# A change to a kernel

A Trainium2 kernel in raw Bass. Each change is traced through the code before it is run; then its result is given, and at the end why.

## The inputs

From the reference program:

~~~python
D_MODEL = 1024
BATCH = 1
SEQ = 512
DEPTH = 2
MIX_WIDTH = D_MODEL
GDN_HEADS = 4
GDN_DK = D_MODEL // 8
GDN_DV = D_MODEL // 8
GDN_CONV = 4
GDN_CHUNK = 64
GDN_QK = GDN_HEADS * GDN_DK
GDN_V = GDN_HEADS * GDN_DV
SC_WIDTH = D_MODEL // 4
SC_CONV = 3
DIFF_HEADS = 4
DIFF_DV = D_MODEL // 16
DIFF_DQK = DIFF_DV // 2
DIFF_QK = DIFF_HEADS * 2 * DIFF_DQK
DIFF_V = DIFF_HEADS * DIFF_DV
ATTN_BLOCK = 128
REL_BUCKETS = 32
REL_MAX_DIST = 128
PEER_HEADS = 8
PEER_KEYS = 128
PEER_EXPERTS = PEER_KEYS * PEER_KEYS
PEER_TOPK = 16
PEER_DKEY = D_MODEL // 4
PEER_BLOCK = 128
EPS = 1e-6
IN_SPLITS = (GDN_QK, GDN_QK, GDN_V, GDN_V, GDN_HEADS, GDN_HEADS,
             SC_WIDTH, SC_WIDTH, SC_WIDTH,
             DIFF_QK, DIFF_QK, DIFF_V)
IN_WIDTH = 2 * GDN_QK + 2 * GDN_V + 2 * GDN_HEADS + 3 * SC_WIDTH + 2 * DIFF_QK + DIFF_V
kernel_name = 'hybrid_gdn_shortconv_diffattn_peer'
_drawn_inputs = setup_inputs
def setup_inputs(seed: int = 0) -> dict:
    key = jax.random.key(seed)
    ks = jax.random.split(key, 20)
    f32 = jnp.float32
    def nrm(k, shape, scale):
        return jax.random.normal(k, shape, f32) * scale
    dt = jnp.exp(jax.random.uniform(ks[6], (DEPTH, GDN_HEADS), f32, math.log(1e-3), math.log(1e-1)))
    return {
        'x': nrm(ks[0], (BATCH, SEQ, D_MODEL), 1.0),
        'rel_bias': nrm(ks[1], (REL_BUCKETS, DIFF_HEADS), 0.5),
        'attn_norm': 1.0 + nrm(ks[2], (DEPTH, D_MODEL), 0.02),
        'w_in': nrm(ks[3], (DEPTH, D_MODEL, IN_WIDTH), D_MODEL ** -0.5),
        'gdn_conv': nrm(ks[4], (DEPTH, GDN_CONV, 2 * GDN_QK + GDN_V), GDN_CONV ** -0.5),
        'gdn_a_log': jnp.log(jax.random.uniform(ks[5], (DEPTH, GDN_HEADS), f32, 1.0, 16.0)),
        'gdn_dt_bias': dt + jnp.log(-jnp.expm1(-dt)),
        'gdn_out_norm': 1.0 + nrm(ks[7], (DEPTH, GDN_DV), 0.02),
        'sc_conv': nrm(ks[8], (DEPTH, SC_CONV, SC_WIDTH), SC_CONV ** -0.5),
        'diff_q_norm': 1.0 + nrm(ks[9], (DEPTH, DIFF_DQK), 0.02),
        'diff_k_norm': 1.0 + nrm(ks[10], (DEPTH, DIFF_DQK), 0.02),
        'diff_lambda': nrm(ks[11], (DEPTH, 4, DIFF_DQK), 0.1),
        'diff_subln': 1.0 + nrm(ks[12], (DEPTH, DIFF_DV), 0.02),
        'w_out': nrm(ks[13], (DEPTH, MIX_WIDTH, D_MODEL), MIX_WIDTH ** -0.5),
        'ffn_norm': 1.0 + nrm(ks[14], (DEPTH, D_MODEL), 0.02),
        'peer_wq': nrm(ks[15], (DEPTH, D_MODEL, PEER_HEADS * PEER_DKEY), D_MODEL ** -0.5),
        'peer_keys': nrm(ks[16], (DEPTH, PEER_HEADS, 2, PEER_KEYS, PEER_DKEY // 2), (PEER_DKEY // 2) ** -0.5),
        'peer_u': nrm(ks[17], (DEPTH, PEER_EXPERTS, D_MODEL), D_MODEL ** -0.5),
        'peer_v': nrm(ks[18], (DEPTH, PEER_EXPERTS, D_MODEL), 0.25),
    }
def setup_inputs(seed=0):
    import zlib
    import numpy as np
    out = dict(_drawn_inputs(seed))
    spreads = {}
    factors = {'gdn_out_norm': 3.085, 'diff_q_norm': 3.234, 'diff_k_norm': 3.213, 'diff_subln': 3.407}
    for name, (base, spread) in spreads.items():
        noise = np.random.default_rng([zlib.crc32(name.encode()), seed]).standard_normal(out[name].shape)
        drawn = base * np.exp(spread * noise) if base else spread * noise
        out[name] = jnp.asarray(drawn.astype(out[name].dtype))
    for name, factor in factors.items():
        out[name] = (out[name] * factor).astype(out[name].dtype)
    return out
~~~

## The kernel

This version passes the check below. Parts that the changes do not touch are left out, as marked.

~~~python
import math
from contextlib import ExitStack
import concourse.bass as bass
import numpy as np
from concourse import mybir
P = 128
D = 1024
SEQ = 512
DEPTH = 2
TILES = SEQ // P
PAIRS = DEPTH * TILES
KC = D // P
# ... lines 13 to 16 left out
IN_W = 3592
C_Z, C_B, C_A, C_SC, C_DQ, C_DV = 1536, 2048, 2052, 2056, 2824, 3336
BLK = IN_W // 8
BUCKETS = 32
# ... lines 21 to 23 left out
GW = 1024
STRIP = 896
# ... lines 26 to 33 left out
SLOTS = 16
LEVELS = 7
WSLOTS = 4
W_ITEMS = 28
PG, PA, P_CW, P_SW, P_ON, P_QG, P_SUB, P_NA, P_DT, P_LAM, P_OFF = 0, 1024, 1032, 1080, 1086, 1214, 1278, 1342, 1346, 1350, 1351
P_W = 1352
PROJ = {"solo": (["nT0", "nT1"] + [f"pj{b}" for b in range(4)], [f"pj{b}" for b in range(4, 8)]),
        "lead": (["nT0", "nT1", "kT0", "kT1"] + [f"{n}{b}" for b in range(4) for n in ("pj", "pk")], [f"{n}{b}" for b in range(4, 8) for n in ("pj", "pk")]),
        "follow": ([], [])}
MIXERS = (["sT0", "sT1", "gcum", "grow"]
          + ["cN0", "cN1", "cN2", "qhT", "khT", "kbT", "kk", "qk", "qgT", "X0"]
          + [f"{n}{m}" for m in range(1, LEVELS - 1) for n in ("X", "D", "DT")] + ["dT", "X6", "DT6"]
          + ["wT", "vn", "oo", "sn", "lg00", "lg01", "yT"]
          + [n for h in range(1, 4) for n in (f"lg{h}0", f"lg{h}1", f"aT{h-1}", f"pv{h-1}")] + ["aT3", "pv3", "zT"]
# ... lines 48 to 56 stand in the diff
    "follow": "n0:LUUUUUUV pj0:UUUU pj1:UUUU pj2:UUUU pj3:UUUU xT:UUV pj4:UU pj5:UUV pj6:UU pj7:UUV conv:UUV cN:UUV kbT:UUV "
              "X0:UUV L1:UUUV L2:UU L3:UUV L4:UU L5:UUV L6:UUU vn:UUUUUUU sn:UUUV y:GSH at1:CUUUU at2:UUUUUVV at3:UUUUUVV pv3:UUUUUVV op0:UUUUUUUUUV op1:UUUUUU nm:UU "
              "wq0:UUUUUUU wq1:UUUUUUU wq2:UUUUUUU wq3:UUUUUUUV " + SELECT,
    None: "end:L" + "UUUUUV" * 12 + "UUUUGUUUUSHUUUUC" + "UUUUV" * 14 + "GVVC" + "V" * NV}
def sequence(plan, first=False):
    out, row, n = [], 0, dict.fromkeys("ULHGCS", 0)
    n["V"] = EARLY
    for part in plan.split():
        where, kinds = part.split(":")
        for kind in kinds:
            if not (first and kind == "V" and n["V"] < NV):
                out.append((where, kind, n[kind], row))
                row += {"U": 1, "V": UNIT}.get(kind, 0)
            n[kind] += 1
    assert n["U"] == K and n["V"] in (2 * NV + EARLY, 3 * NV) and [n[k] for k in "LHGCS"] == [1, 1, 2, 2, 1] and row % SLOTS == 0
# ... lines 72 to 91 stand in the diff
          diff_k_norm, diff_lambda, diff_subln, w_out, ffn_norm, peer_wq, peer_keys, peer_u, peer_v,
          bucket_onehot, out, strip_scr, keys_scr, par_scr, proj_scr):
    f32, i32, u32 = mybir.dt.float32, mybir.dt.int32, mybir.dt.uint32
    ALU = mybir.AluOpType
# ... lines 96 to 98 left out
    with ctx:
# ... lines 100 to 103 left out
        hbuf = sb("hbuf", TILES * D)
        ring = sb("ring", SLOTS * D)
# ... lines 106 to 108 left out
        nT = sb("nT", D)
        n2A = sb("n2A", D)
        proj, projB = sb("proj", IN_W), sb("projB", IN_W)
# ... lines 112 to 129 left out
        ar = sb("arena", 5672)
        work = [ctx.enter_context(nc.psum_tensor(f"work{b}", [P, 512], f32)) for b in range(BANKS)]
        accs = ctx.enter_context(nc.psum_tensor("accs", [P, D], f32))
        n2U = ctx.enter_context(nc.psum_tensor("n2U", [P, D], f32))
        acc = [accs[:, 512 * c:512 * c + 512] for c in range(2)]
        idle = acc + [n2U[:, 512 * c:512 * c + 512] for c in range(2)]
        step_names = ["var_ready", "sd_ready", "h_copied", "ssq_ready",
# ... lines 137 to 141 left out
        late_names = ["dve_chain", "normed", "par_loaded", "keys_loaded", "gates_arg", "gates_exp", "gelu_ready", "coef_ready"]
# ... lines 143 to 148 left out
        S = Turn([{n: sem(f"{n}_{p}") for n in late_names} for p in range(2)], {n: sem(n) for n in step_names})
        full = Turn([[sem(f"bank_full{b}_{p}") for b in range(BANKS)] for p in range(2)])
        free = Turn([[sem(f"bank_free{b}_{p}") for b in range(BANKS)] for p in range(2)])
        TURN = {"solo": 0, "lead": 0, "follow": 1, None: 0}
# ... lines 153 to 157 left out
        row_in = [sem(f"row{r}") for r in range(SLOTS)]
        usedU, usedV, idx_ready, idxR_ready, blocks_ready = sem("usedU"), sem("usedV"), sem("idx_ready"), sem("idxR_ready"), sem("blocks_ready")
        wrow = [sem(f"weights{i}") for i in range(WSLOTS)]
# ... lines 161 to 166 left out
        pro_strip, pro_gain, pro_taps, pro_rest = sem("pro_strip"), sem("pro_gain"), sem("pro_taps"), sem("pro_rest")
# ... lines 168 to 177 left out
        conv_x, conv_y, sT, xs, tapv = ar[:, 0:1572], ar[:, 1572:3108], ar[:, 3108:3876], ar[:, 3876:4136], ar[:, 4136:5672]
        sq, kb, qhT, khT, kbT, qgT = ar[:, 0:1024], ar[:, 1024:1536], ar[:, 1536:2048], ar[:, 2048:2560], ar[:, 2560:3072], ar[:, 3072:3584]
        et, lt, xm, mxa = ar[:, 3584:4096], ar[:, 4096:4608], ar[:, 4608:5120], ar[:, 5120:5632]
        mxb, tm = ar[:, 0:512], ar[:, 512:1024]
        ttm = proj[:, 0:512]
        gbc, nwT, vnew, osb = proj[:, 0:512], kbT, xm, mxa
        qn, kn, vb = proj[:, 0:512], proj[:, 512:1024], proj[:, 1024:1536]
        nTk = ar[:, 3108:4132]
# ... lines 186 to 192 stand in the diff
        ssq, var, sd, rstd = small[:, 0:16], small[:, 16:32], small[:, 32:48], small[:, 48:64]
        beta, xa, g, ga1, ga2 = small[:, 64:68], small[:, 68:72], small[:, 72:76], small[:, 76:80], small[:, 80:84]
        gc, gl, eg, egl, ed, gdif = small[:, 84:88], small[:, 88:92], small[:, 92:96], small[:, 96:100], small[:, 100:104], small[:, 104:108]
        lmax, lneg, lsum, lrec = small[:, 108:116], small[:, 116:124], small[:, 124:132], small[:, 132:140]
        lcoef, ccur, gsum = small[:, 140:144], small[:, 144:145], small[:, 146:154]
        grec, coff = small[:, 154:162], small[:, 162:163]
        w_in_d = w_in.rearrange("l (k p) n -> l p k n", p=P)
        w_out_d = w_out.rearrange("l (k p) n -> l p k n", p=P)
        wq_d = peer_wq.rearrange("l (k p) n -> l p k n", p=P)
        uT = peer_u.rearrange("l e d -> (l e) d")
        vT = peer_v.rearrange("l e d -> (l e) d")
        def wslot(i, n):
            s = (i % WSLOTS) * 2048
# ... lines 206 to 212 stand in the diff
            step(PAIRS, None, True)
        def items_before(t, mode):
            if mode == "solo":
                return W_ITEMS * t
            both = 2 * W_ITEMS - FIRST_ITEM["follow"]
            return both // 2 * (t - int(mode == "follow")) + (2 * W_ITEMS - both) + (W_ITEMS if mode == "follow" else 0)
        mode = ["solo"]
        def raw():
            return projB if mode[0] == "follow" else proj
        def par_of(l):
            return (par[:], par1)[l]
        def order(a, first):
            return ORDER["first" if first else a]
# ... lines 226 to 233 left out
        def row_count(t, row, first):
            return 16 * (row // SLOTS + 1 + (0 if first else 2 * K // SLOTS * (t - 1) - UNIT * (NV - EARLY) // SLOTS))
# ... lines 236 to 239 left out
        def _(sp):
            h3, x3 = hbuf[:].rearrange("p (t d) -> p t d", t=TILES), x[0].rearrange("(t p) d -> p t d", p=P)
# ... lines 242 to 245 left out
            def tables():
# ... lines 247 to 250 left out
                for h in range(4):
                    src = strip_scr[h].rearrange("p n -> (p n)")[127:127 + P * (GW - 1)].rearrange("(p n) -> p n", n=GW - 1)[:, 0:STRIP]
                    sp.dma_start(strip[:, h * STRIP:(h + 1) * STRIP], src).then_inc(pro_strip, 16)
                sp.wait_ge(pro_done, 1)
                sp.wait_ge(pro_ffn, 32)
                sp.dma_start(par_scr[1], par1).then_inc(pro_scr, 16)
                sp.wait_ge(pro_keyT, 8)
# ... lines 258 to 264 stand in the diff
                    if first and i == 20:
# ... lines 266 to 273 stand in the diff
                        src, n, half, b = wq_d, 512, i % 2, (i - 20) // 2
# ... lines 275 to 281 stand in the diff
            out_d = out[0].rearrange("(t p) d -> p t d", p=P)
            sp.wait_ge(out_ready, 1)
            sp.dma_start(out_d[:, 0:TILES - 1], h3[:, 0:TILES - 1]).then_inc(out_done, 16)
            sp.wait_ge(out_ready, 2)
            sp.dma_start(out_d[:, TILES - 1:TILES], h3[:, TILES - 1:TILES]).then_inc(out_done, 16)
            sp.wait_ge(out_done, 32)
        @block.gpsimd
        def _(pool):
# ... lines 290 to 309 left out
            for l in range(DEPTH):
                if l:
                    pool.dma_start(par_of(l)[:, PA:PA + KC], attn_norm[l].rearrange("(k p) -> p k", p=P), allow_slow_non_contiguous=True).then_inc(pro_misc, 16)
                for d, src in ((P_ON, gdn_out_norm[l]), (P_QG, diff_q_norm[l]), (P_QG + 32, diff_k_norm[l]), (P_SUB, diff_subln[l]),
                               (P_NA, gdn_a_log[l]), (P_DT, gdn_dt_bias[l])):
                    w = src.shape[0]
                    pool.dma_start(par_of(l)[:, d:d + w], src.partition_broadcast(P)).then_inc(pro_misc, 16)
# ... lines 317 to 321 left out
            for l in range(DEPTH):
                pool.dma_start(par_of(l)[:, PG:PG + D], ffn_norm[l].partition_broadcast(P)).then_inc(pro_ffn, 16)
            def slot_free(t, first, row, before, seen):
                if row >= SLOTS:
                    tt, (kind, n) = t, before[row - SLOTS]
                elif first:
                    return
                else:
                    tt, (kind, n) = t - 1, LAST[row]
                if seen.get((kind, row < SLOTS), -1) >= n:
                    return
                seen[kind, row < SLOTS] = n
                if kind == "U":
# ... lines 335 to 338 left out
            def gather(table, idx, row):
                s = row % SLOTS
                nc.gpsimd.indirect_dma_start(ring[:, s * D:(s + 1) * D], None, table, bass.IndirectOffsetOnAxis(ap=idx, axis=0)).then_inc(row_in[s], 16)
            def step(t, a, gathered, first=False):
                if not gathered:
                    return
                before, seen = rows_of(order(a, first)), {}
                for _, kind, n, row in order(a, first):
                    if kind == "U":
                        if n % HALF == 0:
                            pool.wait_ge(idx_ready, 2 * t - 1 + n // HALF)
                            pool.sem_inc(drained_tick, 1)
                        slot_free(t, first, row, before, seen)
                        gather(uT, idxU[:, n:n + 1], row)
                    if kind == "V":
                        if n == EARLY or n % NV == 0:
                            pool.wait_ge(idxR_ready, 2 * (t - 1) + n // NV)
                            pool.sem_inc(drained_tick, 1)
                        for r in range(UNIT):
                            slot_free(t, first, row + r, before, seen)
                            kk = UNIT * unit_of(n) + r
                            gather(vT, idxR[:, kk:kk + 1], row + r)
            schedule(pool, step)
        @block.scalar
        def _(act):
            now = [0]
            def filled(name):
                b, o = BANK[mode[0]][name]
                if name in PRODUCTS[mode[0]]:
                    act.wait_ge(w_used, items_before(now[0], mode[0]) + PRODUCTS[mode[0]][name] - FIRST_ITEM[mode[0]] + 2)
                else:
                    act.wait_ge(full[b], FULL[mode[0]][name])
                return work[b]
            def empty(name, dst, cols, scale=None, src=None):
                w = filled(name)
                s = w[:, 0:cols] if src is None else src(w)
                kw = {} if scale is None else {"scale": scale}
                nc.scalar.activation(dst, s, ACT.Copy, **kw).then_inc(free[BANK[mode[0]][name][0]], 1)
            def got(name, dst):
                empty(name, dst, 512)
            def got_normed(name, dst, i):
                w = filled(name)
                for k in range(4):
                    ins = nc.scalar.activation(dst[:, P * k:P * k + P], w[:, P * k:P * k + P], ACT.Copy, scale=par[:, PA + 4 * i + k:PA + 4 * i + k + 1])
                ins.then_inc(free[BANK[mode[0]][name][0]], 1)
            roots = [0]
            def root(n):
                roots[0] += 1
                act.wait_ge(S["var_ready"], roots[0])
                nc.scalar.activation(sd[:, 0:n], var[:, 0:n], ACT.Sqrt).then_inc(S["sd_ready"], 1)
# ... lines 389 to 392 left out
                    act.wait_ge(S["coef_ready"], q // NV)
                for r in range(UNIT):
                    d, kk = UNIT * (q % WBUFS) + r, UNIT * unit_of(q) + r
                    nc.scalar.activation(wv[:, d * QUARTER:(d + 1) * QUARTER], stack[:], ACT.Copy, scale=coefR[:, kk:kk + 1]).then_inc(blocks_ready, 1)
# ... lines 397 to 407 stand in the diff
                    root(1)
                mix("n1")
                if lead:
                    act.wait_ge(S["h_copied"], 2)
                    nc.scalar.activation(proj[:, 2048:3072], n2A[:], ACT.Square, accum_out=ssq[:, 0:1]).then_inc(S["ssq_ready"], 1)
                    root(1)
                if not follow:
                    for i in range(2):
                        got_normed(f"nT{i}", nT[:, 512 * i:512 * i + 512], i)
                if lead:
                    for i in range(2):
                        got_normed(f"kT{i}", nTk[:, 512 * i:512 * i + 512], i)
                def proj_out(b):
                    mix(f"pj{b}")
                    if follow:
                        return
                    empty(f"pj{b}", proj[:, b * BLK:(b + 1) * BLK], BLK)
                    if lead:
                        empty(f"pk{b}", projB[:, b * BLK:(b + 1) * BLK], BLK)
                for b in range(4):
                    proj_out(b)
                for i in range(3):
                    empty(f"xT{i}", v3(conv_x, 12, 131)[:, 4 * i:4 * i + 4, 3:131], 512, src=lambda w: v3(w[:], 4, P))
                mix("xT")
# ... lines 432 to 444 left out
                empty("sT1", sT[:, 512:768], 256)
                mix("conv")
                empty("gcum", small[:, 84:92], 8)
# ... lines 448 to 453 left out
                for i in range(3):
                    got(f"cN{i}", proj[:, 512 * i:512 * i + 512])
                mix("cN")
                root(8)
                mix("kbT")
                got("qhT", qhT)
                got("khT", khT)
                got("kbT", kbT)
                got("qgT", qgT)
                mix("X0")
                for m in range(1, LEVELS):
                    mix(f"L{m}")
                    if m == 3:
                        root(16)
                    if m == LEVELS - 1:
# ... lines 469 to 472 left out
                        nc.scalar.activation(kdst, v3(w[:, 256:512], 2, P), ACT.Copy).then_inc(free[BANK[mode[0]]["dT"][0]], 1)
                        nc.scalar.activation(vcache[:, bass.ds(jj * 256, 256)], raw()[:, C_DV:C_DV + 256], ACT.Copy).then_inc(S["kv_stored"], 1)
                    got(f"X{m}", xm)
                empty("wT", nwT, 512, scale=-1.0)
                got("vn", vnew)
                got("oo", osb)
                mix("vn")
                mix("sn")
                root(4)
# ... lines 482 to 487 left out
                got("yT", nT[:, 0:512])
                mix("y")
                for h in range(4):
                    for m in range(2):
                        act.wait_ge(S["lg_ready"], 2 * h + m + 1)
                        o = ((h % 2) * 2 + m) * 512
                        nc.scalar.activation(lgs[:, o:o + 512], lgs[:, o:o + 512], ACT.Exp, bias=lneg[:, 2 * h + m:2 * h + m + 1],
                                             accum_out=lsum[:, 2 * h + m:2 * h + m + 1]).then_inc(S["exp_ready"], 1)
                    if h:
                        mix(f"at{h}")
                        got(f"aT{h-1}", aTs[:, 512 * ((h - 1) % 2):512 * ((h - 1) % 2) + 512])
                        empty(f"pv{h-1}", od[:, 64 * (h - 1):64 * h], 64)
                got("aT3", aTs[:, 512:1024])
                empty("pv3", od[:, 192:256], 64)
                mix("pv3")
                root(4)
                empty("zT", nT[:, 768:1024], 256)
# ... lines 505 to 508 left out
                    act.wait_ge(pro_scr, 16 * 7)
                act.dma_start(keysT, keys_scr[bass.ds(layer(j), 1)].rearrange("o p n -> p (o n)")).then_inc(S["keys_loaded"], 16)
                mix("nm")
                act.wait_ge(S["h_copied"], {"solo": 2, "lead": 3, "follow": 1}[mode[0]])
                nc.scalar.activation(junk, n2A[:], ACT.Square, accum_out=ssq[:, 0:1]).then_inc(S["ssq_ready"], 1)
# ... lines 514 to 519 stand in the diff
                    for s in stale()[i::4]:
                        act.sem_clear(s)
                for i in range(4):
                    got(f"qT{i}", qTp[:, 512 * i:512 * i + 512])
# ... lines 524 to 546 stand in the diff
                act.sem_inc(met, 1)
            def exps():
                act.wait_ge(pro_misc, 16 * 17)
                for l in range(DEPTH):
# ... lines 551 to 563 left out
            def prepare(name):
                if name == "pj2":
                    exps()
                if name == "conv":
                    strips_out()
                if name in ("at1", "at2"):
# ... lines 570 to 573 left out
            def step(t, a, gathered, first=False):
                mode[0] = a
                turn(a, first)
                def mix(name):
                    if not gathered:
                        prepare(name)
                    for where, kind, n, _ in order(a, first):
                        if gathered and where == name and kind == "V":
                            blocks_to(t, first, n)
# ... lines 583 to 590 stand in the diff
        @block.tensor
        def _(pe):
            def fill(name):
                b, o = BANK[mode[0]][name]
# ... lines 595 to 597 left out
            def filled(name, ins):
                ins.then_inc(full[BANK[mode[0]][name][0]], 1)
            def out_of(name):
                b, o = BANK[mode[0]][name]
                pe.wait_ge(free[b], o)
            def flip(name, blocks, cols=P):
                w = fill(name)
                for i, s in enumerate(blocks):
                    ins = nc.tensor.transpose(w[:, i * P:(i + 1) * P], s, ident[:])
                filled(name, ins)
            def blocks(ap, n):
                return [ap[:, i * P:(i + 1) * P] for i in range(n)]
# ... lines 610 to 614 left out
            def rows_v(t, first, q, row):
# ... lines 616 to 618 left out
                for r in range(UNIT):
                    pe.wait_ge(row_in[(row + r) % SLOTS], row_count(t, row + r, first))
                for c in range(2):
                    for r in range(UNIT):
                        d, s = UNIT * (q % WBUFS) + r, (row + r) % SLOTS
                        ins = nc.tensor.matmul(acc[c][quarter(r), :], wv[:, d * QUARTER:(d + 1) * QUARTER], ring[:, s * D + 512 * c:s * D + 512 * c + 512],
                                               start=(unit_of(q) == 0), stop=(unit_of(q) == 2 * NV - 1))
                ins.then_inc(usedV, 1)
            def product(j, names, i0, n):
                for name, left in zip(names, (nT, nTk)):
                    w = fill(name)
                    for half in range(2):
                        i = i0 + half
                        pe.wait_ge(wrow[i % WSLOTS], 16 // WSLOTS * items_before(j, mode[0]) + 16 * ((i - FIRST_ITEM[mode[0]]) // WSLOTS + 1))
                        for k in range(4):
                            kc = 4 * half + k
                            ins = nc.tensor.matmul(w[:, 0:n], left[:, kc * P:(kc + 1) * P], wslot(i, n)[:, k, :], start=(kc == 0), stop=(kc == 7))
                        if name == names[-1]:
                            ins.then_inc(w_used, 1)
                    if name != names[-1]:
                        filled(name, ins)
            def stage_a(j, mix):
                mix("n0")
                mix("n1")
                lead, follow = mode[0] == "lead", mode[0] == "follow"
                if not follow:
                    pe.wait_ge(S["normed"], 1)
                    for i in range(2):
                        flip(f"nT{i}", blocks(proj[:, 512 * i:512 * i + 512], 4))
                if lead:
                    pe.wait_ge(S["normed"], 2)
                    for i in range(2):
                        flip(f"kT{i}", blocks(n2A[:, 512 * i:512 * i + 512], 4))
                for n in {"solo": ("nT0", "nT1"), "lead": ("nT0", "nT1", "kT0", "kT1"), "follow": ()}[mode[0]]:
                    out_of(n)
                for b in range(8):
                    if not follow:
                        product(j, (f"pj{b}", f"pk{b}") if lead else (f"pj{b}",), 2 * b, BLK)
                    mix(f"pj{b}")
                    if b == 3:
                        if not follow:
                            for i in range(4):
                                out_of(f"pj{i}")
                        for i in range(3):
                            flip(f"xT{i}", blocks(raw()[:, 512 * i:512 * i + 512], 4))
                        mix("xT")
                if not follow:
                    for b in range(4, 8):
                        out_of(f"pj{b}")
                flip("sT0", blocks(raw()[:, C_SC:C_SC + 512], 4))
                flip("sT1", blocks(raw()[:, C_SC + 512:C_SC + 768], 2))
                mix("conv")
# ... lines 671 to 677 left out
                for i in range(3):
                    flip(f"cN{i}", blocks(conv_y[:, 512 * i:512 * i + 512], 4))
                mix("cN")
                pe.wait_ge(S["qk_scaled"], 1)
                flip("qhT", blocks(qn, 4))
                flip("khT", blocks(kn, 4))
                pe.wait_ge(S["kb_ready"], 1)
                flip("kbT", blocks(kb, 4))
                mix("kbT")
                for n in ("qhT", "khT", "kbT"):
                    out_of(n)
                heads("kk", [(khT[:, h * P:(h + 1) * P], kbT[:, h * P:(h + 1) * P]) for h in range(GH)])
                heads("qk", [(khT[:, h * P:(h + 1) * P], qhT[:, h * P:(h + 1) * P]) for h in range(GH)])
                pe.wait_ge(S["qg_ready"], 1)
                flip("qgT", blocks(qn, 4))
                pe.wait_ge(S["mx_ready"], 1)
                heads("X0", [(mxa[:, h * P:(h + 1) * P], ident[:]) for h in range(GH)])
                mix("X0")
                for m in range(1, LEVELS):
                    mx = (mxa, mxb)[m % 2]
                    if m == LEVELS - 1:
                        pe.wait_ge(S["dqk_ready"], 1)
                        flip("dT", blocks(raw()[:, C_DQ:C_DQ + 512], 4))
                    pe.wait_ge(S["mx_ready"], m + 1)
                    out_of(f"D{m-1}" if m > 1 else "X0")
                    heads(f"X{m}", [(mx[:, h * P:(h + 1) * P], tm[:, h * P:(h + 1) * P]) for h in range(GH)])
                    mix(f"L{m}")
                    out_of(f"X{m}")
                    if m == 1:
                        pe.wait_ge(S["TT_ready"], 1)
                    else:
                        out_of(f"DT{m-1}")
                    if m < LEVELS - 1:
                        heads(f"D{m}", [(ttm[:, h * P:(h + 1) * P], xm[:, h * P:(h + 1) * P]) for h in range(GH)])
                    heads(f"DT{m}", [(xm[:, h * P:(h + 1) * P], ttm[:, h * P:(h + 1) * P]) for h in range(GH)])
                out_of(f"DT{LEVELS-1}")
                pe.wait_ge(S["kd_ready"], 1)
                heads("wT", [(kb[:, h * P:(h + 1) * P], ttm[:, h * P:(h + 1) * P]) for h in range(GH)])
                out_of("wT")
                out_of("qgT")
                w = fill("vn")
# ... lines 719 to 722 left out
                filled("vn", ins)
                mix("vn")
                out_of("vn")
# ... lines 726 to 732 left out
                heads("sn", [(kn[:, h * P:(h + 1) * P], vnew[:, h * P:(h + 1) * P]) for h in range(GH)])
                mix("sn")
                out_of("dT")
# ... lines 736 to 742 left out
                def values(h):
                    pe.wait_ge(S["attn_ready"], h + 1)
                    lg = lgs[:, (h % 2) * 1024:(h % 2) * 1024 + 512]
                    flip(f"aT{h}", blocks(lg, 4))
                    out_of(f"aT{h}")
# ... lines 748 to 754 left out
                flip("yT", blocks(osb, 4))
# ... lines 756 to 761 left out
                mix("pv3")
                pe.wait_ge(S["yd_ready"], 1)
                flip("zT", blocks(od, 2))
                out_of("yT")
                out_of("zT")
                pe.wait_ge(S["ysc_ready"], 1)
                for i in range(2):
                    product(j, (f"op{i}",), 16 + 2 * i, 512)
                    mix(f"op{i}")
                mix("nm")
                pe.wait_ge(S["normed"], {"solo": 2, "lead": 3, "follow": 1}[mode[0]])
                for i in range(2):
                    flip(f"mT{i}", blocks(n2A[:, 512 * i:512 * i + 512], 4))
                for i in range(2):
                    out_of(f"mT{i}")
                for i in range(4):
                    product(j, (f"wq{i}",), 20 + 2 * i, 512)
                    mix(f"wq{i}")
                for i in range(4):
                    out_of(f"wq{i}")
                    flip(f"qT{i}", blocks(proj[:, 512 * i:512 * i + 512], 4))
                out_of("qT3")
                pe.wait_ge(S["keys_loaded"], 16)
                for i in range(4):
# ... lines 786 to 791 stand in the diff
                pe.wait_ge(pro_misc, 16 * 17)
                for b in range(12):
                    nc.tensor.transpose(accs[:, b * 8:(b + 1) * 8], taps[0:8, b * P:(b + 1) * P], ident[0:8, 0:8])
                for b in range(2):
# ... lines 796 to 817 left out
            def prepare(name):
                if name == "pj2":
                    tap_columns()
                if name == "conv":
                    bias_strips()
                if name in ("at1", "at2"):
# ... lines 824 to 828 left out
            def step(t, a, gathered, first=False):
                mode[0] = a
                turn(a, first)
                def mix(name):
                    if not gathered:
                        prepare(name)
                    for where, kind, n, row in order(a, first):
                        if gathered and where == name and kind == "V":
                            rows_v(t, first, n, row)
                if not a:
                    mix("end")
                    return
                stage_a(t, mix)
                pe.drain().then_inc(pe_end, 1)
                pe.wait_ge(step_go, t + 2)
                pe.sem_inc(met, 1)
            schedule(pe, step)
        @block.vector
        def _(dve):
# ... lines 848 to 855 left out
            def filled(name, j=None):
                b, o = BANK[mode[0]][name]
                if name in PRODUCTS[mode[0]]:
                    dve.wait_ge(w_used, items_before(j, mode[0]) + PRODUCTS[mode[0]][name] - FIRST_ITEM[mode[0]] + 2)
                else:
                    dve.wait_ge(full[b], FULL[mode[0]][name])
                return work[b], (free[b], o)
            def emptied(name):
                b, o = BANK[mode[0]][name]
                dve.wait_ge(free[b], o)
            roots = [0]
            def root(n, width):
                V.tensor_scalar(var[:, 0:n], ssq[:, 0:n], 1.0 / width, EPS, ALU.mult, ALU.add).then_inc(S["var_ready"], 1)
                roots[0] += 1
                dve.wait_ge(S["sd_ready"], roots[0])
                link(V.reciprocal(rstd[:, 0:n], sd[:, 0:n]))
            def squares(tmp, ap, n, w):
                link(V.tensor_tensor(tmp, ap, ap, ALU.mult))
                link(V.tensor_reduce(ssq[:, 0:n], v3(tmp, n, w), AX, ALU.add))
            def dot(t, first, kk, row):
                s = row % SLOTS
                dve.wait_ge(row_in[s], row_count(t, row, first))
                rw = ring[:, s * D:(s + 1) * D]
                V.tensor_tensor_reduce(out=rw, in0=rw, in1=n2U[:], scale=1.0, scalar=0.0, op0=ALU.mult, op1=ALU.add,
                                       accum_out=hid[:, kk:kk + 1]).then_inc(usedU, 1)
            def top16(n, w, src, vals, inds, mix, r):
                for part in range(2):
                    o = 8 * part
                    for i in range(n):
                        ins = V.max(out=vals[:, 16 * i + o:16 * i + o + 8], in_=src[:, w * i:w * i + w])
                    link(ins)
                    mix(f"r{r + 3 * part}")
                    for i in range(n):
                        ins = V.max_index(out=inds[:, 16 * i + o:16 * i + o + 8], in_max=vals[:, 16 * i + o:16 * i + o + 8], in_values=src[:, w * i:w * i + w])
# ... lines 890 to 892 left out
                    if part == 0:
                        for i in range(n):
                            ins = V.match_replace(out=src[:, w * i:w * i + w], in_to_replace=vals[:, 16 * i:16 * i + 8],
                                                  in_values=src[:, w * i:w * i + w], imm_value=-3e38)
                        link(ins)
                        mix(f"r{r + 2}")
            def stage_a(j, mix, u, first):
                jj = j % TILES
                lead, follow = mode[0] == "lead", mode[0] == "follow"
                if not follow:
                    link(V.tensor_copy(proj[:, 0:1024], cut(hbuf, D, jj)), "h_copied")
# ... lines 904 to 908 left out
                if not follow:
                    dve.wait_ge(S["ssq_ready"], 1)
                    root(1, D)
                    V.tensor_scalar(proj[:, 0:1024], proj[:, 0:1024], rstd[:, 0:1], None, ALU.mult).then_inc(S["normed"], 1)
                if lead:
                    link(V.tensor_copy(n2A[:], cut(hbuf, D, (j + 1) % TILES)), "h_copied")
                    dve.wait_ge(S["ssq_ready"], 2)
                    root(1, D)
                    V.tensor_scalar(n2A[:], n2A[:], rstd[:, 0:1], None, ALU.mult).then_inc(S["normed"], 1)
# ... lines 918 to 965 left out
                mix("cN")
                emptied("cN0")
                emptied("cN1")
                qk = proj[:, 0:1024]
                squares(sq, qk, 8, P)
                root(8, 1.0)
                link(V.tensor_scalar(rstd[:, 0:4], rstd[:, 0:4], P ** -0.5, None, ALU.mult))
                link(V.tensor_tensor(v3(qk, 8, P), v3(qk, 8, P), rep(rstd[:, 0:8], 2, P), ALU.mult), "qk_scaled")
# ... lines 974 to 977 left out
                mix("kbT")
# ... lines 979 to 981 left out
                filled("kbT")
# ... lines 983 to 995 left out
                mix("X0")
                w, fr = filled("X0")
# ... lines 998 to 1001 left out
                for m in range(1, LEVELS):
# ... lines 1003 to 1007 left out
                    if m == 3:
                        root(16, 32)
                        link(V.tensor_tensor(v3(dqk, 16, 32), v3(dqk, 16, 32), rep(rstd[:, 0:16], 2, 32), ALU.mult))
                        d4 = dqk.rearrange("p (a b c) -> p a b c", a=2, b=8)
                        link(V.tensor_tensor(d4, d4, rep(v3(par[:, P_QG:P_QG + 64], 2, 32), 2, 8), ALU.mult), "dqk_ready")
                    if m < LEVELS - 1:
                        w, fr = filled(f"D{m}")
# ... lines 1015 to 1017 left out
                mix("vn")
                w, fr = filled("sn")
# ... lines 1020 to 1022 left out
                mix("sn")
                emptied("oo")
                squares(dsq, osb, 4, P)
                root(4, P)
                link(V.tensor_tensor(v3(osb, 4, P), v3(osb, 4, P), rep(rstd[:, 0:4], 2, P), ALU.mult))
# ... lines 1028 to 1031 left out
                def logits(h):
# ... lines 1033 to 1035 left out
                    for m in range(2):
# ... lines 1037 to 1039 left out
                        link(V.tensor_tensor_reduce(out=lgs[:, o:o + 512], in0=w[:], in1=win[:, 512 * h:512 * h + 512], scale=1.0, scalar=-3e38,
                                                    op0=ALU.add, op1=ALU.max, accum_out=lmax[:, i:i + 1]), fr)
# ... lines 1042 to 1056 left out
                mix("pv3")
# ... lines 1058 to 1060 left out
                root(4, 64)
                link(V.tensor_tensor(v3(od, 4, 64), v3(od, 4, 64), rep(rstd[:, 0:4], 2, 64), ALU.mult))
                link(V.tensor_tensor(v3(od, 4, 64), v3(od, 4, 64), rep(par[:, P_SUB:P_SUB + 64], 1, 4), ALU.mult), "yd_ready")
                for i in range(2):
                    mix(f"op{i}")
                    w, fr = filled(f"op{i}", j)
                    hh = hbuf[:, bass.ds(jj * D + 512 * i, 512)]
                    link(V.tensor_tensor(hh, hh, w[:], ALU.add), fr)
                link(V.tensor_copy(n2A[:], cut(hbuf, D, jj)), "h_copied")
                mix("nm")
                dve.wait_ge(S["ssq_ready"], {"solo": 2, "lead": 3, "follow": 1}[mode[0]])
# ... lines 1072 to 1077 stand in the diff
                for c in range(2):
                    select(c, mix)
            def select(c, mix):
                def part(ap, n):
# ... lines 1082 to 1087 left out
                top16(8, P, part(scores, 1024), tv, part(topi, 128), mix, o)
# ... lines 1089 to 1101 left out
                for half, e in ((0, ea), (1, eb)):
                    if half == 0:
# ... lines 1104 to 1108 left out
                    link(V.tensor_tensor(o4, o4, rep(i4[:, :, half, :], 2, TOPK), ALU.mult))
                    link(V.tensor_reduce(e, v3(oh, HALF, TOPK), AX, ALU.add))
                    mix(f"r{o + 8 + half}")
# ... lines 1112 to 1118 left out
            def sums_in(t, q):
                dve.wait_ge(usedV, units_v(t, q))
                hh = cut(hbuf, D, (t - 2) % TILES if q == NV else TILES - 1)
# ... lines 1122 to 1140 left out
            def step(t, a, gathered, first=False):
                mode[0] = a
                turn(a, first)
                count.clear()
                roots[0] = 0
                def mix(name):
                    if not gathered and name == "n1":
                        prepare()
                    if not gathered and name == "nm":
                        dve.wait_ge(pro_ffn, 32)
                        dve.wait_ge(pro_rest, 16)
                    for where, kind, n, row in order(a, first):
                        if not gathered or where != name:
                            continue
                        if kind == "U":
                            dot(t, first, n, row)
                        if kind == "L":
                            rows_by_quarter(0)
                        if kind == "S" and not first:
                            sums_in(t, NV)
                        if kind == "H":
                            rows_by_quarter(1)
                        if kind == "C":
                            coefs(n)
                        if kind == "S" and not a:
                            dve.sem_inc(out_ready, 1)
                if not a:
                    mix("end")
                    sums_in(t, 3 * NV)
                    dve.sem_inc(out_ready, 1)
                    return
                stage_a(t, mix, gathered, first)
                link(V.tensor_copy(n2U[:], n2A[:]))
                meet(t)
# ... lines 1175 to 1227 left out
def _bucket_onehot():
    half = BUCKETS // 2
# ... lines 1230 to 1257 left out
~~~

## The check

Each version is built for the chip and then run in the instruction-level simulator with its race detector on. The run must end, and the outputs must be finite and agree with the reference within bounds. A version can fail by a data race, a semaphore race, a deadlock, NaN or inf, wrong values, a read of memory that it has not written, or a refusal by the build. The simulator fills memory that was never written with NaN and refuses most reads of bytes that still belong to an earlier tile.

## Change 1, to the kernel above

~~~diff
--- before.py
+++ after.py
@@ -48,9 +48,9 @@
           + ["op0", "op1", "mT0", "mT1"] + [f"wq{i}" for i in range(4)] + [f"qT{i}" for i in range(4)] + [f"sc{i}" for i in range(4)])
 SELECT = "sc:G r0:V r1:V r2:CV r3:V r5:V r9:V r11:V r13:V r15:V r17:V r20:V r21:V"
 PLAN = {
-    "solo": "n0:LVVVVVVVVVVVV n1:UUU pj0:UUUUUU pj1:UUUUUU pj2:UUUUUU pj3:UUUUUU xT:U pj4:UUUU pj5:UUUU pj6:UUUU pj7:UUUUUUUUU conv:U cN:U kbT:U X0:U "
-            "L1:UUU L2:UU L3:UU L4:UU L5:UU L6:G vn:CS sn:HV y:V at1:UUUUUV at2:UUUUUV at3:UUUUUV pv3:UUUUUV op0:UUUUUUUUU op1:UUUUUU nm:U "
-            "wq0:UUUUUUU wq1:UUUUUUUV wq2:UUUUUUU wq3:UUUUUUUV " + SELECT,
+    "first": "n0:LVVVVVVVVVVVVUUUUUU pj0:UUUU pj1:UUUU pj2:UUUU pj3:UUUU xT:UUU pj4:UUU pj5:UUU pj6:UUU pj7:UUU conv:UUU cN:UUU kbT:UUU X0:UUU "
+            "L1:UUUU L2:UUUU L3:UUUU L4:UUUU L5:UUUG L6:CSUU vn:UU sn:UVV y:V at1:UUUUUV at2:UUUUUV at3:UUUUUV pv3:UUUUUV op0:UUUUUUUUH op1:UUUUUV nm:UU "
+            "wq0:UUUUU wq1:UUUUU wq2:UUUUU wq3:UUUUU " + SELECT,
     "lead": "n0:L n1:UUUUUUUU pj0:UUUUUUU pj1:UUUUUUUV pj2:UUUUUUU pj3:UUUUUUUV xT:U pj4:UUUU pj5:UUUUV pj6:UUUUV pj7:UUUUUUUUU conv:V "
             "cN:UV kbT:UV X0:V L1:UUUV L2:UV L3:UV L4:UGV L5:U L6:UUS vn:UUUUUC sn:HV y:V at1:UUUUUV at2:UUUUUV at3:UUUUUV pv3:UUUUU op0:UUUUUUUU op1:UUUUUV nm:U "
             "wq0:UUUUUU wq1:UUUUUV wq2:UUUUU wq3:UUUUV " + SELECT,
@@ -72,20 +72,20 @@
     return out
 def rows_of(seq):
     return [(kind, n) for _, kind, n, _ in seq for _ in range({"U": 1, "V": UNIT}.get(kind, 0))]
-ORDER = {**{m: sequence(PLAN[m]) for m in PLAN}, "first": sequence(PLAN["solo"], True)}
-LAST = rows_of(ORDER["solo"])[-SLOTS:]
-assert all(rows_of(ORDER[m])[-SLOTS:] == LAST for m in ("first", "lead", "follow"))
+ORDER = {**{m: sequence(PLAN[m]) for m in PLAN}, "first": sequence(PLAN["first"], True), "solo": []}
+LAST = rows_of(ORDER["first"])[-SLOTS:]
+assert all(rows_of(ORDER[m])[-SLOTS:] == LAST for m in ("lead", "follow"))
 QUARTER = P // UNIT
 WBUFS = 4
 AHEAD = 2
 BANKS = 4
 TAIL_PRODUCTS = {**{f"op{b}": 16 + 2 * b for b in range(2)}, **{f"wq{b}": 20 + 2 * b for b in range(4)}}
-PRODUCTS = {"solo": {**{f"pj{b}": 2 * b for b in range(8)}, **TAIL_PRODUCTS}, "lead": {**{f"pk{b}": 2 * b for b in range(8)}, **TAIL_PRODUCTS},
+PRODUCTS = {"solo": {**{f"pj{b}": 2 * b for b in range(8)}, **TAIL_PRODUCTS, **{f"pk{b}": W_ITEMS + 2 * b for b in range(8)}}, "lead": {**{f"pk{b}": 2 * b for b in range(8)}, **TAIL_PRODUCTS},
             "follow": TAIL_PRODUCTS}
 FIRST_ITEM = {"solo": 0, "lead": 0, "follow": 16}
 BANK, FULL = {}, {}
 for _mode, (_a, _b) in PROJ.items():
-    _g = _a + ["xT0", "xT1", "xT2"] + _b + MIXERS
+    _g = _a + ["xT0", "xT1", "xT2"] + _b + MIXERS + (["kT0", "kT1"] + [f"pk{b}" for b in range(8)] if _mode == "solo" else [])
     BANK[_mode] = {n: (i % BANKS, i // BANKS + 1) for i, n in enumerate(_g)}
     FULL[_mode] = {n: sum(i % BANKS == k % BANKS and m not in PRODUCTS[_mode] for k, m in enumerate(_g[:i + 1])) for i, n in enumerate(_g)}
 def build(nc, x, rel_bias, attn_norm, w_in, gdn_conv, gdn_a_log, gdn_dt_bias, gdn_out_norm, sc_conv, diff_q_norm,
@@ -186,7 +186,7 @@
         win, lgs, aTs, qTa, dsq = ar[:, 0:2048], ar[:, 2048:4096], ar[:, 4096:5120], n2A[:, 0:256], n2A[:, 256:768]
         od, odsq = proj[:, 0:256], proj[:, 256:512]
         keysT, qTp, cand, onehot, junk = ar[:, 0:2048], ar[:, 2048:4096], ar[:, 0:2048], ar[:, 2048:4096], ar[:, 4096:5120]
-        scores = proj[:, 0:2048]
+        scores, second = proj[:, 0:2048], ar[:, 4096:5120]
         topv, topi, topf = proj[:, 2048:2304], proj[:, 2304:2560].bitcast(u32), proj[:, 2560:2816]
         best, pos, posx = proj[:, 2816:2944], proj[:, 2944:3072].bitcast(u32), proj[:, 3072:3200].bitcast(u32)
         posf, e0, e1 = proj[:, 3200:3328], proj[:, 3328:3456], proj[:, 3456:3584]
@@ -206,7 +206,7 @@
             return wring[:, s:s + 4 * n].rearrange("p (k n) -> p k n", k=4)
         def schedule(eng, step):
             step(0, "solo", False)
-            step(1, "solo", True, True)
+            step(1, "follow", True, True)
             with eng.Fori(2, PAIRS - 1, 2) as t:
                 step(t, "lead", True)
                 step(t + 1, "follow", True)
@@ -258,7 +258,7 @@
                 for l in range(DEPTH):
                     sp.dma_start(keys_scr[l], keys_out[:, 2048 * l:2048 * l + 2048]).then_inc(pro_scr, 16)
             def weights(j, mode, first=False):
-                for i in range(FIRST_ITEM[mode], W_ITEMS):
+                for i in range(FIRST_ITEM[mode], W_ITEMS + (16 if mode == "solo" else 0)):
                     if first and i == 16:
                         sp.dma_start(v3(keys_in, 32, P), peer_keys.rearrange("l h p n d -> n (l h p) d")).then_inc(pro_key, 16)
                         sp.dma_start(h3[:, 1:TILES], x3[:, 1:TILES]).then_inc(pro_rest, 16)
@@ -266,8 +266,8 @@
                         tables()
                     if not (first and i < WSLOTS):
                         sp.wait_ge(w_used, items_before(j, mode) + (i - FIRST_ITEM[mode] - WSLOTS + 1))
-                    if i < 16:
-                        src, n, half, b = w_in_d, BLK, i % 2, i // 2
+                    if i < 16 or i >= W_ITEMS:
+                        src, n, half, b = w_in_d, BLK, i % 2, i % W_ITEMS // 2
                     elif i < 20:
                         src, n, half, b = w_out_d, 512, i % 2, (i - 16) // 2
                     else:
@@ -275,7 +275,7 @@
                     sp.dma_start(wslot(i, n), src[bass.ds(layer(j), 1), :, 4 * half:4 * half + 4, n * b:n * b + n].rearrange("o p k n -> p (o k) n")
                                  ).then_inc(wrow[i % WSLOTS], 16)
             weights(0, "solo", True)
-            weights(1, "solo")
+            weights(1, "follow")
             with sp.Fori(2, PAIRS - 1, 2) as j:
                 weights(j, "lead")
                 weights(j + 1, "follow")
@@ -397,11 +397,11 @@
             def blocks_to(t, first, q):
                 for i in range(q if q % NV == 0 else q + AHEAD, min(q + AHEAD, q // NV * NV + NV - 1) + 1):
                     coef_blocks(t, first, i)
-            def stage_a(j, mix, u):
+            def stage_a(j, mix, u, first):
                 now[0] = j
                 roots[0] = 0
                 mix("n0")
-                lead, follow = mode[0] == "lead", mode[0] == "follow"
+                lead, follow, solo = mode[0] == "lead", mode[0] == "follow", mode[0] == "solo"
                 if not follow:
                     act.wait_ge(S["h_copied"], 1)
                     nc.scalar.activation(proj[:, 1024:2048], proj[:, 0:1024], ACT.Square, accum_out=ssq[:, 0:1]).then_inc(S["ssq_ready"], 1)
@@ -514,6 +514,10 @@
                 root(1)
                 for i in range(2):
                     got(f"mT{i}", nT[:, 512 * i:512 * i + 512])
+                if solo:
+                    act.wait_ge(pro_rest, 16)
+                    nc.scalar.activation(projB[:, 0:D], hbuf[:, D:2 * D], ACT.Square, accum_out=ssq[:, 0:1]).then_inc(S["ssq_ready"], 1)
+                    root(1)
                 for i in range(4):
                     mix(f"wq{i}")
                     got(f"wq{i}", proj[:, 512 * i:512 * i + 512])
@@ -524,23 +528,32 @@
                 for i in range(4):
                     got(f"sc{i}", scores[:, 512 * i:512 * i + 512])
                 mix("sc")
-                if follow:
+                def second_out(blocks):
+                    for b in blocks:
+                        if solo:
+                            empty(f"pk{b}", projB[:, b * BLK:(b + 1) * BLK], BLK)
+                if solo:
+                    for i in range(2):
+                        got_normed(f"kT{i}", nT[:, 512 * i:512 * i + 512], i)
+                if follow and not first:
                     act.wait_ge(S["normed"], 1)
                     act.dma_start(par[:], par_scr[1:2].rearrange("o p n -> p (o n)")).then_inc(S["par_loaded"], 16)
                 for c in range(2):
                     for i in range(8):
                         mix(f"r{11 * c + i}")
+                    second_out(range(4 * c, 4 * c + 3))
                     act.wait_ge(S["gates_arg"], c + 1)
                     b = best[:, HALF * c:HALF * c + HALF]
                     nc.scalar.activation(b, b, ACT.Exp).then_inc(S["gates_exp"], 1)
                     for i in range(8, 11):
                         mix(f"r{11 * c + i}")
+                    second_out(range(4 * c + 3, 4 * c + 4))
             def gelu(t, c):
                 act.wait_ge(usedU, K * (t - 1) + HALF * (c + 1))
                 h = hid[:, HALF * c:HALF * c + HALF]
                 nc.scalar.activation(h, h, ACT.Gelu).then_inc(S["gelu_ready"], 1)
-            def finish(t, a):
-                if a == "follow":
+            def finish(t, a, first):
+                if a == "follow" and not first:
                     act.wait_ge(S["par_loaded"], 16)
                 act.drain().then_inc(act_end, 1)
                 act.wait_ge(step_go, t + 1)
@@ -583,8 +596,8 @@
                         if gathered and where == name and kind == "G":
                             gelu(t, n)
                 if a:
-                    stage_a(t, mix, gathered)
-                    finish(t + 1, a)
+                    stage_a(t, mix, gathered, first)
+                    finish(t + 1, a, first)
                 else:
                     mix("end")
             schedule(act, step)
@@ -786,6 +799,14 @@
                     out_of(f"qT{i}")
                     heads(f"sc{i}", [(qTp[:, 512 * i + a * P:512 * i + (a + 1) * P], keysT[:, 512 * i + a * P:512 * i + (a + 1) * P]) for a in range(4)])
                 mix("sc")
+                if mode[0] == "solo":
+                    pe.wait_ge(S["normed"], 3)
+                    for i in range(2):
+                        flip(f"kT{i}", blocks(second[:, 512 * i:512 * i + 512], 4))
+                    for i in range(2):
+                        out_of(f"kT{i}")
+                    for b in range(8):
+                        product(j, (f"pk{b}",), W_ITEMS + 2 * b, BLK)
                 for i in range(22):
                     mix(f"r{i}")
             def tap_columns():
@@ -1072,6 +1093,10 @@
                 root(1, D)
                 link(V.scalar_tensor_tensor(out=n2A[:], in0=n2A[:], scalar=rstd[:, 0:1], in1=par[:, PG:PG + D],
                                             op0=ALU.mult, op1=ALU.mult), "normed")
+                if mode[0] == "solo":
+                    dve.wait_ge(S["ssq_ready"], 3)
+                    root(1, D)
+                    V.tensor_scalar(second, hbuf[:, D:2 * D], rstd[:, 0:1], None, ALU.mult).then_inc(S["normed"], 1)
                 for i in range(4):
                     mix(f"wq{i}")
                 mix("sc")
~~~

### Trace

1. The diff, in order.
 - PLAN drops "solo" and gains "first"; ORDER["solo"] becomes []; LAST comes from "first".
 - PRODUCTS["solo"] gains pk0..7 at items 28..42; BANK and FULL for solo gain kT0, kT1, pk0..7.
 - `second` = ar[:, 4096:5120].
 - Step 1 runs as "follow".
 - SP streams 44 items in step 0 and 12 in step 1.
 - ACT adds a Square of tile 1 into projB and ssq, a root, the kT and pk copies, and skips the par reload in the first follow.
 - PE adds kT flips and eight products.
 - DVE adds ssq_ready 3, a root, a write of `second` and a third normed.

2. Plan counts. The `end` plan has 12+14+2+16 = 44 V with NV 16, and 48 is required, so EARLY is 4. "first" has V: n0 12, sn 2, y 1, at1..pv3 4, op1 1, SELECT 12 = 32; 32+4 = 36 = 2*NV+EARLY. U: 6+16+3+12+12+16+3+2+2+1+20+8+5+2+20 = 128 = K. L 1, H 1, G 2, C 2, S 1. Rows with the first V skipped: 128 + 20*4 = 208 = 13*16; unskipped, 256. The last 16 rows are V 32..35. The asserts hold, and `row_count` subtracts 4*12//16 = 3, which matches 13 rounds instead of 16.

3. Are the dependencies in "first" in order? G0 at L5 needs usedU 64; 65 dots are done after L4. C0 at L6 follows G0. V16 at sn needs idxR_ready 1 from L and coef_ready 1 from L6. H at op0 precedes V32 at r15. The second G at sc has all 128 dots. At at1 the fifth U needs the slot of V16's first row, freed by PE at sn, before at1. No cycle shows.

4. Weight counts. Solo takes items 0..43. `items_before(1, "follow")` = 20*0 + 16 + 28 = 44. For lead at t=2 it is 40+16 = 56 = 44+12. SP's first wait of step 1 is 44+(16-16-4+1) = 41. PE waits wrow[0] for 4*44+16 = 192, the twelfth load of that slot. In step 0, item 28 uses slot 0, b = 0, half 0; item 43 gives b = 7, half 1. ACT waits w_used 28+2b+2 for pk{b}, which the product's two increments reach. These agree.

5. Banks. kT0 follows sc3 in `_g`, and PE fills and ACT empties in the same order: sc, kT, pk. pk names are in PRODUCTS, so FULL skips them, and a one-name `product` does not call `filled`. kT names do use `full`. Closed.

6. Data. ACT's Square reads hbuf tile 1 after pro_rest 16. DVE has waited for it at nm. `second` overlaps junk and aTs; the junk Square precedes the new Square on ACT, and DVE writes `second` after ssq_ready 3. PE reads it after normed 3 (solo counts n1, nm, new). cand and onehot end at column 4096. nT is rewritten by kT after ACT has emptied wq3, whose wait shows the wq products done. The gain is `par` at PA, layer 0, correct for tile 1. projB is written by ACT and read in step 1 after the meeting. Whether prologue aliases lie in projB is in left-out lines.

7. The par reload is needed only before tile 4. It is skipped at t=1 and kept at t=3, with the matching wait in `finish` skipped by the same test. How `turn` treats ("follow", first) is left out.

8. The new root uses var_ready and sd_ready after nm. Are these still live there? ACT's order becomes: mT copies, Square (ssq_ready 3), `root(1)` with `.then_inc(S["sd_ready"], 1)`, then for i in 0..3: wq copy and `for s in stale()[i::4]: act.sem_clear(s)`. The composition of `stale()` is left out. The names tell something: `late_names` are doubled by turn, `step_names` are not. normed is late and is waited for after sc by ACT in follow; keys_loaded, gates_arg and coef_ready are also waited for late. ssq_ready, var_ready, sd_ready and h_copied had their last use at nm. `roots[0]` restarts at 0 in every step, so the single semaphores must be cleared once a step. ACT's `finish` has no clear: drain, act_end, wait step_go, `act.sem_inc(met, 1)`. A split by lateness fits a clear of the undoubled ones during the wq phase.

9. With that clear, order each wait. ssq_ready: DVE's wait for 3 precedes its var_ready increment, which ACT's root waits for, so the clear is later. var_ready: ACT itself waits. sd_ready: DVE executes `dve.wait_ge(S["sd_ready"], roots[0])` after ACT's Sqrt. ACT's next dependency is got("wq0"), on w_used. PE's wq product depends on normed 2, mT and weights. normed 3 is first awaited by PE after sc. Nothing between ACT's Sqrt and ACT's clears depends on DVE having passed the new sd_ready wait.

10. Before the change the last sd_ready wait was followed by normed 2, which PE awaited before mT and wq, so ACT's clears came after it. The new handshake has no such return path until kT. If sd_ready is cleared first, DVE may also see zero and wait for ever, yet the unordered pair itself is already a semaphore race.

11. Weighing. Plan arithmetic, weight counts, banks and the aliases of `second` close. The remaining place is the clear of sd_ready against DVE's third late root in step 0. It rests on an unseen list, though the split into step and late names and the position of the clears point to it. If the meeting on DVE clears those semaphores instead, the version would be clean, the riskiest access then being `second`, closed by ssq_ready 3 and normed 3. The forecast is a semaphore race in step 0.

Verdict before the run: it fails with a semaphore race (chance of passing: 42 in 100).

### Result

The version failed with a semaphore race.

~~~text
SemaphoreRace: Activation (I-5852) clears semaphore 117:sd_ready from 7 to 0 but is not ordered after these increments of it, which may then land after it:
  Activation (I-5834) (incremented it to 7)
~~~

## Trying a fix

Steps 9 and 10 found it. ACT's seventh root is the new one, so I-5834 raises `sd_ready` to 7 and I-5852 is the clear in the wq loop. The repair must bring DVE's passing of that root back to ACT before the clears; the third `normed` carries it.

~~~diff
--- before.py
+++ after.py
@@ -519,4 +519,5 @@
                     nc.scalar.activation(projB[:, 0:D], hbuf[:, D:2 * D], ACT.Square, accum_out=ssq[:, 0:1]).then_inc(S["ssq_ready"], 1)
                     root(1)
+                    act.wait_ge(S["normed"], 3)
                 for i in range(4):
                     mix(f"wq{i}")
~~~

DVE raises `normed` to 3 only after its wait for `sd_ready` 7, so every clear in ACT's wq loop now follows that increment and wait. DVE needs nothing further from ACT to get there, so no cycle arises; no space or count changes. The remaining risk is a fault hidden so far, most likely in step 1, where `turn` and `stale()` for a first follow are left out, or in a left-out alias of `projB`. Passing is somewhat more likely than not. Chance of passing: 66 in 100.

The patched version passed the check.

The run bears out the missing return path; the patched version was not run on a chip. The patch cures the fault and keeps the whole change. Placed before `mix("wq0")`, the wait also holds back ACT's first wq copy until DVE has written `second`, so that overlap is given up. The doubts about `turn`, `stale()` and `projB` were guesses at left-out lines; this check found no fault there. The same wait could instead stand in the loop after the first `got`, just before the first clears, and would then leave that copy free. That the clear named in the message is one of the clears in the wq loop is inferred, since the list in `stale()` is left out.

## Why change 1 failed

The rule comes from the message: a clear must be ordered after every increment that it is meant to wipe out, even one that the clearing engine issued itself. The Trainium skill's PSUM page adds that sequencer-only instructions wait for dispatch, not completion.

Before the change the nm root had its return: DVE raised normed 2 after its wait, PE then filled mT0 and mT1, and ACT waited for those banks.

On a chip a late increment or an early clear could strand DVE at its wait; not run.

The trace in hindsight. The forecast was right. Steps 9 and 10 decided it. The stress differs: step 11 sets the clear "against DVE's third late root", whereas the message names the clear against ACT's own increment. Both come from the same missing path, and the patched version orders both.

Steps 8 to 11 rested on the left-out list in `stale()`; the message settles that ACT clears `sd_ready`, and the passing run fits a clear in the wq loop. The recounted plan sums (128 U, 32 V, 208 rows), item counts (44, 56, 41) and `wrow` value 192 hold.

To carry over. When a change adds one more handshake just before a block of semaphore clears, check that the clearing engine waits for something that follows both the last increment and its last waiter; issuing the increment earlier on the same engine is not enough.
